# A change to a kernel

A Trainium2 kernel in raw Bass. Each change is traced through the code before it is run; then its result is given, and at the end why.

## The inputs

From the reference program:

~~~python
D_MODEL = 1024
BATCH = 1
SEQ = 256
DEPTH = 2
HEAD_DIM = 64
A_HEADS = 8
A_KV = 2
B_HEADS = 8
B_KV = 2
C_HEADS = 16
D_FF = 2816
GRID_W = 64
Q_BLOCK = 128
WINDOW = 128
NA_KH = 8
NA_KW = 16
ROPE_THETA = 10000.0
EPS = 1e-6
EVEN_IN = (A_HEADS + 2 * A_KV + B_HEADS + 2 * B_KV) * HEAD_DIM
EVEN_OUT = (A_HEADS + B_HEADS) * HEAD_DIM
ODD_IN = 3 * C_HEADS * HEAD_DIM
ODD_OUT = C_HEADS * HEAD_DIM
NEG_INF = -1e30
DEPTH_2 = 1
N_ATTN_HEADS = 8
ATTN_HEAD_DIM = 64
ATTN_WIDTH = N_ATTN_HEADS * ATTN_HEAD_DIM
N_REC_HEADS = 4
REC_HEAD_DIM = 128
REC_WIDTH = N_REC_HEADS * REC_HEAD_DIM
D_MIX = ATTN_WIDTH + REC_WIDTH
IN_COLS = 3 * ATTN_WIDTH + N_ATTN_HEADS + 4 * REC_WIDTH
CONV_WIDTH = 3
FOX_BLOCK = 128
HGRN_CHUNK = 64
LN_EPS = 1e-5
RMS_EPS = 1e-6
DEEPNORM_ALPHA = (2.0 * DEPTH_2) ** 0.25
DEEPNORM_BETA = (8.0 * DEPTH_2) ** -0.25
_drawn_inputs = setup_inputs
def setup_inputs(seed=0):
    out = dict(first_inputs(seed))
    for name, value in second_inputs(seed + 1).items():
        if name != "x":
            out[name + "_2"] = value
    return out
def setup_inputs(seed=0):
    import zlib
    import numpy as np
    out = dict(_drawn_inputs(seed))
    spreads = {}
    factors = {'a_q_norm': 6.509,
     'a_k_norm': 7.196,
     'b_sink': 8.0,
     'c_rel_bias': 3.087,
     'fox_f_bias_2': 4.666,
     'fox_norm_g_2': 3.433,
     'hgrn_norm_g_2': 6.089,
     'ln_mix_b_2': 2.846,
     'conv_b_2': 8.0,
     'ln_ffn_b_2': 2.737}
    for name, (base, spread) in spreads.items():
        noise = np.random.default_rng([zlib.crc32(name.encode()), seed]).standard_normal(out[name].shape)
        drawn = base * np.exp(spread * noise) if base else spread * noise
        out[name] = __import__('jax').numpy.asarray(drawn.astype(out[name].dtype))
    for name, factor in factors.items():
        out[name] = (out[name] * factor).astype(out[name].dtype)
    return out
~~~

## The kernel

This version passes the check below. Parts that the changes do not touch are left out, as marked.

~~~python
from contextlib import ExitStack
import numpy as np
import concourse.bass as bass
from concourse import mybir
F32 = mybir.dt.float32
F32R = mybir.dt.float32r
I32 = mybir.dt.int32
U32 = mybir.dt.uint32
ACT = mybir.ActivationFunctionType
ALU = mybir.AluOpType
AX_X = mybir.AxisListType.X
P = 128
# ... lines 13 to 15 left out
KC = DM // P
FF = 2816
UNIT = 2048
RING = 3
LOOKAHEAD = 2
FF_STEPS = FF // 256
# ... lines 22 to 34 left out
C_IDENT = 0
# ... lines 36 to 41 left out
C_N = C_LEVEL + 64 * len(LEVELS)
def constant_table():
# ... lines 44 to 75 left out
    for h in range(8):
        for part in range(2):
            t[64 * (h % 2) + 32 * part + h, C_FOX + h // 2] = 1
# ... lines 79 to 82 left out
def build(nc, io, out):
    ctx = ExitStack()
    with ctx:
# ... lines 86 to 93 left out
        raw = [sb(f"raw{n}", [P, UNIT]) for n in range(RING)]
        w_hi = [sb(f"w_hi{n}", [P, UNIT], F32R) for n in range(RING)]
        w_lo = [sb(f"w_lo{n}", [P, UNIT], F32R) for n in range(RING)]
# ... lines 97 to 103 left out
        consts = sb("consts", [P, C_N])
# ... lines 105 to 129 left out
        PS = ctx.enter_context(nc.psum_tensor("ps", [P, 8, 512], F32))
        ident = consts[:, C_IDENT:C_IDENT + P]
        def rope_tab(n, tb):
            at = C_ROPE + (n * TB + tb) * HD
            return consts[:, at:at + HD]
        win_mask = consts[:, C_WIN:C_WIN + TB * S]
        nb_mask = consts[:, C_NB:C_NB + S]
        causal_mask = consts[:, C_CAUSAL:C_CAUSAL + P + S]
        fox_pick = consts[:, C_FOX:C_FOX + 4]
        fox_col = [consts[:, C_FOX + 4 + n:C_FOX + 5 + n] for n in range(4)]
        mix_gain = consts[:, C_ROPE:C_ROPE + DM]
        wf = consts[:, C_NB:C_NB + 64].rearrange("p (k n) -> p k n", k=KC)
# ... lines 142 to 203 left out
        w_landed = [sem(f"w_landed{n}") for n in range(RING)]
        w_hi_ready = sem("w_hi_ready")
        w_lo_ready = sem("w_lo_ready")
        w_released = sem("w_released")
# ... lines 208 to 222 left out
        def split_hi(act, n, i=0):
            if isinstance(i, int) and n + 3 * i >= TOTAL_UNITS:
                return
            slot = n % RING
            act.wait_ge(w_landed[slot], 16 * i + 16 * loads(n))
            if n >= RING:
                act.wait_ge(w_released, 3 * i + (n - RING + 1))
            act.activation(w_hi[slot][:, :], raw[slot][:, :], ACT.Copy).then_inc(w_hi_ready, 1)
        def split_lo(dve, n, i=0):
            if isinstance(i, int) and n + 3 * i >= TOTAL_UNITS:
                return
            slot = n % RING
            dve.wait_ge(w_hi_ready, 3 * i + (n + 1))
            dve.tensor_tensor(w_lo[slot][:, :], raw[slot][:, :], w_hi[slot][:, :].bitcast(F32),
                              ALU.subtract).then_inc(w_lo_ready, 1)
        start_in = sem("start_in")
        start_hi = sem("start_hi")
# ... lines 240 to 250 stand in the diff
            dve.tensor_tensor(w_lo[0][:, f], raw[0][:, f], w_hi[0][:, f].bitcast(F32),
                              ALU.subtract).then_inc((start_lo, w_lo_ready)[part], 1)
        def load_start(sp, w):
            for part in range(2):
                rows = slice(part * DM // 2, (part + 1) * DM // 2)
                sp.dma_start(feat_view(raw[0])[:, 4 * part:4 * part + 4, :],
                             w[rows, 0:256].rearrange("(k p) n -> p k n", p=P)).then_inc((start_in, w_landed[0])[part], 16)
        def load_unit(sp, n, src, view, i=0):
            slot = n % RING
            if n >= RING:
                sp.wait_ge(w_lo_ready, 3 * i + (n - RING + 1))
            sp.dma_start(view(raw[slot]), src).then_inc(w_landed[slot], 16)
        def feat_view(w):
            return w[:, :].rearrange("p (k n) -> p k n", k=KC)
# ... lines 265 to 272 left out
        def load_ranges(sp, n, w, half, cols):
            slot = n % RING
            sp.wait_ge(w_lo_ready, n - RING + 1)
            for a, col in enumerate(cols):
                sp.dma_start(tok_view(raw[slot])[:, :, 256 * a:256 * a + 256],
                             w[half * 512:(half + 1) * 512, col:col + 256].rearrange("(k p) n -> p k n", p=P))\
                  .then_inc(w_landed[slot], 16)
        def down_src(w, row):
            return w[bass.ds(row, 256), :].rearrange("(k p) n -> p k n", p=P)
        def three(mm, o, ahi, alo, bhi, blo, first, last):
            mm(o, ahi, bhi, start=first, stop=False)
            mm(o, alo, bhi, start=False, stop=False)
            return mm(o, ahi, blo, start=False, stop=last)
        QUARTERS = [(0, 0), (1, 0), (0, 1), (1, 1)]
        def feat_unit(pe, n, bank, i=0, ready=None, between=None, parts=(0, 1)):
            slot = n % RING
            if 0 in parts:
                pe.wait_ge(w_lo_ready, 3 * i + (n + 1))
            for t in parts:
                if between is not None and t == 1:
                    between(pe)
                for k in range(KC):
                    if ready is not None and t == 0:
                        ready(pe, k)
                    a, b = feat_view(w_hi[slot]), feat_view(w_lo[slot])
                    last = three(pe.matmul, PS[:, bank, t * S:(t + 1) * S],
                                 a[:, k, t * P:(t + 1) * P], b[:, k, t * P:(t + 1) * P],
                                 h_hi[:, k, :], h_lo[:, k, :], k == 0, k == KC - 1)
            if 1 in parts:
                last.then_inc(w_released, 1)
        def feat_unit_first(pe, n, bank, norm):
# ... lines 304 to 306 left out
            else:
                pe.wait_ge(w_lo_ready, n + 1)
            a, b = feat_view(w_hi[slot]), feat_view(w_lo[slot])
            for half in range(2):
                if n == 0 and half == 1:
                    pe.wait_ge(w_lo_ready, 1)
                for t in range(2):
                    f = slice(t * P, (t + 1) * P)
                    for k in range(4 * half, 4 * half + 4):
                        if t == 0:
                            norm.ready(pe, k)
# ... lines 318 to 320 left out
                        last = pe.matmul(o, a[:, k, f], h_lo[:, k, :], start=False, stop=k == KC - 1,
                                         skip_group_check=True)
                    if norm.at and (half, t) == (0, 0):
                        norm.pe_turn(pe, 3)
            last.then_inc(w_released, 1)
        def wide_hi(pe, slot, t, bank, ks):
            a = feat_view(w_hi[slot])
            for k in ks:
                pe.matmul(PS[:, bank, :], a[:, k, t * P:(t + 1) * P], h_both[:, :, k, :],
                          start=k == 0, stop=False, skip_group_check=True)
        def wide_lo(pe, slot, t, bank, ks):
            b = feat_view(w_lo[slot])
            for k in ks:
                last = pe.matmul(PS[:, bank, 0:S], b[:, k, t * P:(t + 1) * P], h_hi[:, k, :],
                                 start=False, stop=k == KC - 1, skip_group_check=True)
            return last
        def wide_unit(pe, n, bank, i=0, between=None):
            slot = n % RING
            pe.wait_ge(w_hi_ready, 3 * i + (n + 1))
            for t in range(2):
                wide_hi(pe, slot, t, bank + t, range(KC))
            if between is not None:
                between(pe)
            pe.wait_ge(w_lo_ready, 3 * i + (n + 1))
            for t in range(2):
                last = wide_lo(pe, slot, t, bank + t, range(KC))
# ... lines 347 to 368 stand in the diff
            pe.wait_ge(w_lo_ready, n + 1)
            for half in range(2):
                norm.ready(pe, 4 * half)
                ks = range(4 * half, 4 * half + 4)
                for t in range(2):
                    wide_hi(pe, slot, t, t, ks)
                    last = wide_lo(pe, slot, t, t, ks)
                    if half == 0:
                        norm.pe_turn(pe, 2 + t)
            last.then_inc(w_released, 1)
        def feat_unit_halves(pe, n, bank, norm):
            slot = n % RING
            pe.wait_ge(w_lo_ready, n + 1)
            a, b = feat_view(w_hi[slot]), feat_view(w_lo[slot])
            for half in range(2):
                norm.ready(pe, 4 * half)
                for t in range(2):
                    f = slice(t * P, (t + 1) * P)
                    for k in range(4 * half, 4 * half + 4):
# ... lines 388 to 390 left out
                        last = pe.matmul(o, a[:, k, f], h_lo[:, k, :], start=False, stop=k == KC - 1,
                                         skip_group_check=True)
                    if half == 0:
                        norm.pe_turn(pe, 2 + t)
            last.then_inc(w_released, 1)
# ... lines 396 to 398 left out
        def tok_unit(pe, n, half, banks, ready=None, done=None, between=None, parts=(0, 1), src=None, off=0,
# ... lines 400 to 402 left out
            if 0 in parts:
                pe.wait_ge(w_lo_ready, n + 1)
            a, b = tok_view(w_hi[slot]), tok_view(w_lo[slot])
            for tb in parts:
                for pos, k in enumerate(order):
                    kk, at = 4 * half + k, 4 * half + pos
                    if ready is not None and tb == 0:
                        ready(pe, kk)
                    last = three(pe.matmul, PS[:, banks[tb], :],
                                 hi[:, kk - off, tb * P:(tb + 1) * P], lo[:, kk - off, tb * P:(tb + 1) * P],
                                 a[:, k, :], b[:, k, :], at == 0, at == KC - 1)
                if done is not None and tb == 0:
                    last.then_inc(done, 1)
                if between is not None and tb == 0:
                    between(pe)
            if 1 in parts:
                last.then_inc(w_released, 1)
        def tok_quarters(pe, n, banks, ready, src, pos, phase, order, done):
            slot = n % RING
            hi, lo = src
            if 0 in pos:
                pe.wait_ge(w_lo_ready, n + 1)
            a, b = tok_view(w_hi[slot]), tok_view(w_lo[slot])
            for tb in range(TB):
                for p in pos:
                    k, at = order[p], 4 * phase + p
                    if tb == 0:
                        ready(pe, 4 * phase + k)
                    last = three(pe.matmul, PS[:, banks[tb], :], hi[:, k, tb * P:(tb + 1) * P],
                                 lo[:, k, tb * P:(tb + 1) * P], a[:, k, :], b[:, k, :], at == 0, at == KC - 1)
                if tb == 0 and phase and 3 in pos:
                    last.then_inc(done, 1)
            if 3 in pos:
                last.then_inc(w_released, 1)
        def down_unit(pe, n, first, last_unit, i=0, between=None):
            hi, lo = (gu_last_hi, gu_last_lo) if last_unit else (gu_hi, gu_lo)
            slot = n % RING
            pe.wait_ge(w_lo_ready, 3 * i + (n + 1))
            a, b = down_view(w_hi[slot]), down_view(w_lo[slot])
            for q, (tb, half) in enumerate(QUARTERS):
                for k in range(2):
                    last = three(pe.matmul, PS[:, 4 + 2 * tb + half, :],
# ... lines 445 to 447 left out
                if last_unit and q < 3:
                    last.then_inc(bank_done, 1)
                    if between is not None:
                        between(pe, q)
            return last.then_inc(w_released, 1)
# ... lines 453 to 474 left out
        class LateNorm:
# ... lines 476 to 495 left out
            def pe_turn(self, pe, q):
                tb, half = QUARTERS[q]
                self.x_wait(pe, q)
                if self.banks[q] in self.banks[:q]:
                    pe.wait_ge(self.lo, 16 * self.at + 4 * self.banks.index(self.banks[q]) + 4)
                for k in range(4):
                    kk = 4 * half + k
                    m = pe.transpose(self.sums(q, k), X[:, tb, kk * P:(kk + 1) * P], ident)
                m.then_inc(self.turned, 1)
            def ready(self, pe, k):
                pe.wait_ge(self.lo, 16 * self.at + (5 + k if k < 4 else 9 + k))
            def act_square(self, act, q):
                tb, half = QUARTERS[q]
                self.x_wait(act, q)
                f = slice(half * 512, (half + 1) * 512)
                act.activation(XN[:, tb, f], X[:, tb, f], ACT.Square, scale=1.0 / 32.0,
                               accum_out=ss[:, 2 * half + tb:2 * half + tb + 1]).then_inc(self.square, 1)
            def act_hi(self, act, q):
                tb, half = QUARTERS[q]
                act.wait_ge(self.turned, 4 * self.at + q + 1)
                for k in range(4):
                    kk = 4 * half + k
                    m = act.activation(h_hi[:, kk, tb * P:(tb + 1) * P], self.sums(q, k), ACT.Copy,
# ... lines 519 to 526 left out
            def dve_lo(self, dve, q):
                tb, half = QUARTERS[q]
                dve.wait_ge(self.hi, 4 * self.at + q + 1)
                for k in range(4):
                    kk = 4 * half + k
                    at = slice(tb * P, (tb + 1) * P)
# ... lines 533 to 549 left out
            def pe_wide(self, pe):
                self.wait_rs(pe)
                for tb in range(TB):
                    m = pe.transpose(PS[:, self.wide_bank, tb * P:(tb + 1) * P], rs_tok[:, tb:tb + 1].to_broadcast([P, P]), ident)
                m.then_inc(self.wide_turned, 1)
            def act_wide(self, act):
                act.wait_ge(self.wide_turned, self.wides)
                act.activation(rs_wide[:, :], PS[:, self.wide_bank, 0:S], ACT.Copy).then_inc(self.wide_ready, 1)
# ... lines 558 to 561 left out
        class Norm:
# ... lines 563 to 570 left out
            def pe_turn(self, pe, q):
                tb, half = QUARTERS[q]
                pe.wait_ge(self.normed, self.at * 4 + q + 1)
                for k in range(4):
                    kk = 4 * half + k
                    m = pe.transpose(PS[:, self.banks[q], k * P:(k + 1) * P], self.src[:, tb, kk * P:(kk + 1) * P], ident)
                m.then_inc(self.turned, 1)
            def pe(self, pe, half=None):
                for q, tb, half in self.quarters(half):
# ... lines 580 to 582 left out
                    for k in range(4):
                        kk = 4 * half + k
                        m = pe.transpose(PS[:, self.banks[q], k * P:(k + 1) * P], self.src[:, tb, kk * P:(kk + 1) * P], ident)
                    m.then_inc(self.turned, 1)
            def ready(self, pe, k):
                if k in (0, 4):
                    pe.wait_ge(self.lo, self.at * 4 + (2 if k == 0 else 4))
            def act(self, act, half=None):
                for q, tb, half in self.quarters(half):
                    act.wait_ge(self.turned, self.at * 4 + q + 1)
                    act.activation(h_hi[:, 4 * half:4 * half + 4, tb * P:(tb + 1) * P],
                                   PS[:, self.banks[q], :].rearrange("p (k t) -> p k t", k=4), ACT.Copy)\
# ... lines 595 to 604 left out
        class Ffn:
# ... lines 606 to 625 left out
                u = self.u0
                if u:
                    load_unit(sp, u, feat_src(self.wg, 0), feat_view)
                load_unit(sp, u + 1, feat_src(self.wu, 0), feat_view)
                load_unit(sp, u + 2, feat_src(self.wg, 256), feat_view)
                load_unit(sp, u + 3, feat_src(self.wu, 256), feat_view)
                load_unit(sp, u + 4, down_src(self.wd, 0), down_view)
                with sp.Fori(0, FF_STEPS - 2) as i:
                    load_unit(sp, u + 5, feat_src(self.wg, i * 256 + 512), feat_view, i)
                    load_unit(sp, u + 6, feat_src(self.wu, i * 256 + 512), feat_view, i)
                    load_unit(sp, u + 7, down_src(self.wd, i * 256 + 256), down_view, i)
                load_unit(sp, u + 3 * FF_STEPS - 1, down_src(self.wd, FF - 256), down_view)
            def pe(self, pe, following=None):
                u = self.u0
                if self.conv:
# ... lines 641 to 647 stand in the diff
                pe.wait_ge(self.gulo_done, self.b + 1)
                down_unit(pe, u + 4, True, False)
                with pe.Fori(0, FF_STEPS - 2) as i:
                    self.up(pe, u + 5, 0, i, i + 2)
                    self.up(pe, u + 6, 1, i, i + 2)
                    pe.wait_ge(self.gulo_done, i + (self.b + 2))
                    down_unit(pe, u + 7, False, False, i)
                pe.wait_ge(self.gulo_done, self.b + FF_STEPS)
                def turns(pe, q):
                    if q:
                        following.pe_turn(pe, q - 1)
                down_unit(pe, u + 3 * FF_STEPS - 1, False, True, between=None if following is None else turns)
                if following is not None:
                    following.pe_turn(pe, 2)
            def up(self, pe, n, which, i, free, between=None):
# ... lines 663 to 665 left out
            def act_second_halves(self, act, which, at):
                act.wait_ge(w_released, self.u0 + 1 + which + at)
                o = (conv_u[:, which] if self.conv else (ffn_act, ffn_up)[which]).rearrange("p (t s) -> p t s", t=2)
                act.activation(o, PS[:, 2 * which:2 * which + 2, S:2 * S], ACT.Copy)                   .then_inc((self.gate_second, self.up_second)[which], 1)
# ... lines 670 to 697 left out
            def act_step(self, act, i, first):
# ... lines 699 to 720 left out
                last = isinstance(i, int) and i == FF_STEPS - 1
                split_first = not last
# ... lines 723 to 725 left out
                if not first and not last:
                    act.wait_ge(w_released, u + 3 * r + 5)
                hi = gu_last_hi if last else gu_hi[:, :, :]
                act.activation(hi, ffn_gu.rearrange("p (t s) -> p t s", t=2), ACT.Copy)\
# ... lines 730 to 739 left out
            def dve_step(self, dve, i, first):
# ... lines 741 to 766 left out
                last = isinstance(i, int) and i == FF_STEPS - 1
                split_first = not last
# ... lines 769 to 771 left out
                hi, lo = (gu_last_hi, gu_last_lo) if last else (gu_hi[:, :, :], gu_lo[:, :, :])
# ... lines 773 to 776 left out
            def dve(self, dve, then=None, following=None):
# ... lines 778 to 785 left out
                for q, (tb, half) in enumerate(QUARTERS):
                    if q == 3:
                        dve.wait_ge(w_released, self.u0 + 3 * FF_STEPS)
# ... lines 789 to 801 left out
        class OutProj:
            def __init__(self, name, w, ready, after, at, banks, alpha=None, src=None, passes=None):
                self.u0, self.w, self.ready, self.after, self.alpha = first_unit[name], w, ready, after, alpha
# ... lines 805 to 810 left out
            def pe(self, pe, j, following=None, parts=(0, 1)):
                half, c = divmod(j, 2)
                def turns(pe):
                    following.pe_turn(pe, 0)
                    following.pe_turn(pe, 1)
                src, off, order = (self.src, 0, (0, 1, 2, 3)) if self.passes is None else \
                    (self.passes[half][1], 0, (0, 2, 1, 3))
                tok_unit(pe, self.u0 + j, half, self.banks[c], ready=self.ready if c == 0 else None,
                         done=out_bank_done if half else None, between=None if following is None else turns,
                         parts=parts, src=src, off=off, order=order)
                if following is not None:
                    following.pe_turn(pe, 2)
            def pe_depth(self, pe, j, pos):
                phase, c = divmod(j, 2)
                hi, lo = self.passes[phase][1]
                at = slice(4 * phase, 4 * phase + 4) if phase else slice(0, 4)
                tok_quarters(pe, self.u0 + j, self.banks[c], self.ready, (hi[:, at], lo[:, at]), pos, phase,
# ... lines 828 to 830 left out
            def dve(self, dve, j, then=None, following=None, split=True):
# ... lines 832 to 836 left out
                for tb in range(TB):
                    if tb == 0:
                        dve.wait_ge(out_bank_done, self.done_before + c + 1)
                    else:
                        dve.wait_ge(w_released, self.u0 + j + 1)
# ... lines 842 to 852 left out
        class Proj:
# ... lines 854 to 893 left out
            def pe(self, pe, n, parts=(0, 1)):
# ... lines 895 to 898 left out
                ready = self.norm.ready if n < 2 and j == n else None
                def turn(pe):
                    self.norm.pe_turn(pe, 3)
# ... lines 902 to 907 left out
                elif isinstance(chunk, Proj.Feat):
                    feat_unit(pe, self.u0 + n, chunk.bank, ready=ready, parts=parts,
                              between=self.norm.pe_wide if self.feat_first and n == 1 else None)
                else:
                    tok_unit(pe, self.u0 + n, j, (chunk.bank, chunk.bank + 1), ready=ready, parts=parts,
# ... lines 913 to 917 left out
            def act(self, act, n, split=True):
# ... lines 919 to 926 left out
                if self.late and isinstance(chunk, Proj.Feat):
                    act.wait_ge(self.dve_out, c + 1)
                    act.activation(chunk.out, chunk.scaled, ACT.Copy).then_inc(self.act_out, 1)
                    return
                act.wait_ge(w_released, self.u0 + n + 1)
                if self.late:
                    self.norm.wait_rs(act)
                    for tb in range(1 if chunk.lo is None else TB):
                        m = act.activation(chunk.out[:, tb, :], src[:, tb, :], ACT.Copy, scale=rs_tok[:, tb:tb + 1])
                    m.then_inc(self.act_out, 1)
                elif chunk.lo is not None:
                    act.activation(chunk.out, src, ACT.Copy).then_inc(self.act_out, 1)
                else:
                    act.activation(chunk.out[:, 0, :], src[:, 0, :], ACT.Copy).then_inc(self.act_out, 1)
            def dve(self, dve, n, split=True):
# ... lines 942 to 946 left out
                dve.wait_ge(w_released, self.u0 + n + 1)
# ... lines 948 to 973 left out
        class Attention:
# ... lines 975 to 1047 left out
            def pe_turn(self, pe, g):
                pe.wait_ge(self.scaled, g + 1)
                self.pe_blocks(pe, g)
            def pe_blocks(self, pe, g):
# ... lines 1052 to 1056 left out
                for n, (kb, tb) in enumerate(blocks):
                    m = pe.transpose(bank[:, n * P:(n + 1) * P],
                                     self.p(g)[:, tb * S + kb * P:tb * S + (kb + 1) * P], ident)
# ... lines 1060 to 1077 left out
            def pe(self, pe, s):
                if 3 <= s <= self.n + 2:
                    self.pe_turn(pe, s - 3)
# ... lines 1081 to 1132 left out
            def act_scale(self, act, g):
                act.wait_ge(self.inverse, g + 1)
                for tb in range(TB):
                    p = self.p(g)[:, tb * S:(tb + 1) * S]
                    m = act.activation(p, p, ACT.Copy, scale=rinv[:, g, tb:tb + 1])
                m.then_inc(self.scaled, 1)
            def act_turned(self, act, g):
# ... lines 1140 to 1143 left out
                act.activation(hi[:, 0:n], bank[:, 0:n], ACT.Copy).then_inc(self.pt_hi_ready, 1)
# ... lines 1145 to 1151 left out
            def halves(self, pair):
                for a in range(2):
                    rows = slice(a * HD, (a + 1) * HD)
# ... lines 1155 to 1163 left out
            def act_out(self, act, pair):
                act.wait_ge(self.out_ready, 2 * pair + 2)
                if self.outs is not None:
                    hi, _, src = self.outs(pair)
                    act.activation(hi, src, ACT.Copy).then_inc(self.hi, 1)
                    return
                for rows, src in self.halves(pair):
                    m = act.activation(self.out_hi[rows, pair, :], src, ACT.Copy)
# ... lines 1172 to 1247 left out
            def ready(self, pe, k):
                if self.outs is not None:
                    half, c = divmod(k, 4)
                    pe.wait_ge(self.lo, 4 * half + 2 * (c % 2) + 2)
                else:
                    pe.wait_ge(self.lo, k + 1)
        class EvenTurn:
# ... lines 1255 to 1275 left out
            def unit_done(self, eng, n):
                eng.wait_ge(w_released, self.proj.u0 + n + 1)
            def act_banded_q(self, act):
                self.unit_done(act, 1)
                self.proj.norm.wait_rs(act)
                act.activation(even_q_raw[:, 1, :], PS[:, 7, :], ACT.Copy, scale=rs_tok[:, 1:2]).then_inc(self.banded_q_in, 1)
            def act_kv(self, act):
                self.unit_done(act, 3)
                for tb in range(TB):
                    act.activation(even_kv_raw[:, tb, :], PS[:, 4 + tb, :], ACT.Copy, scale=rs_tok[:, tb:tb + 1])\
                       .then_inc(self.kv_in, 1)
            def act_v(self, act):
                act.wait_ge(self.kv_in, TB)
                for twin in range(2):
                    act.activation(even_v_hi[:, :, :, twin], even_v_src, ACT.Copy).then_inc(self.v_hi, 1)
            def act_axial_q(self, act):
                self.unit_done(act, 5)
                act.wait_ge(self.rotated, 1)
                for tb in range(TB):
                    act.activation(even_q_raw[:, tb, :], PS[:, 6 + tb, :], ACT.Copy, scale=rs_tok[:, tb:tb + 1])\
# ... lines 1296 to 1303 left out
            def dve_banded_q(self, dve):
# ... lines 1305 to 1310 left out
                for half in range(2):
                    f, g = slice(32 * half, 32 * half + 32), slice(32 - 32 * half, 64 - 32 * half)
# ... lines 1313 to 1321 left out
            def pool_banded_q(self, pool):
# ... lines 1323 to 1327 left out
                for half in range(2):
                    f, g = slice(32 * half, 32 * half + 32), slice(32 - 32 * half, 64 - 32 * half)
# ... lines 1330 to 1332 left out
            def dve_banded_k(self, dve):
# ... lines 1334 to 1337 left out
                for tb in range(TB):
                    cos, sin = rope_tab(2, tb), rope_tab(3, tb)
                    dve.tensor_tensor(t1[:, tb], x[:, tb], cos.unsqueeze(1).to_broadcast([P, 2, HD]), ALU.mult)
                    for half in range(2):
                        f, g = slice(32 * half, 32 * half + 32), slice(32 - 32 * half, 64 - 32 * half)
# ... lines 1343 to 1352 left out
            def axial_products(self, eng, link, tb):
                eng.wait_ge(self.axial_q_in, tb + 1)
                t1, t2 = (z[:, tb, :].rearrange("p (h d) -> p h d", d=HD) for z in (rope_t1, rope_t2))
                for heads, x, part in ((slice(8, 10), even_kv_raw[:, tb, 0:128], 1), (slice(0, 8), even_q_raw[:, tb, :], 0)):
                    n = heads.stop - heads.start
                    x = x.rearrange("p (h d) -> p h d", d=HD)
                    cos, sin = gain_cos[:, tb, part], gain_sin[:, tb, part]
# ... lines 1360 to 1368 left out
            def tables(self, pool):
                pool.wait_ge(self.const, 32)
                for tb in range(TB):
                    for part in range(2):
                        pool.tensor_tensor(gain_cos[:, tb, part], rope_tab(0, tb), qk_gain[:, part], ALU.mult)
                        for half in range(2):
                            o, z = (y.rearrange("p (g a w) -> p g a w", a=2, w=16)[:, :, half, :]
                                    for y in (gain_sin[:, tb, part], rope_tab(1, tb)))
                            g = qk_gain[:, part].rearrange("p (g a w) -> p g a w", a=2, w=16)[:, :, 1 - half, :]
# ... lines 1378 to 1410 left out
            def pe_turn(self, pe, n):
                if n == 0:
                    pe.wait_ge(self.banded_q, 1)
                    pe.wait_ge(self.rotated, 1)
                elif n == 1:
                    pe.wait_ge(self.banded_k, 1)
                else:
                    pe.wait_ge(self.axial, TB)
                    pe.wait_ge(self.att.max_ready, 8)
                    pe.wait_ge(self.att.pt_lo_ready, 8)
                for slot in ((0, 1, 2, 3), (4,), (0, 1, 2, 3, 4))[n]:
                    bank = self.BANKS[slot // 2]
                    for tb in range(TB):
                        m = pe.transpose(PS[:, bank, (slot % 2) * S + tb * P:(slot % 2) * S + (tb + 1) * P],
                                         R[:, tb, slot * P:(slot + 1) * P], ident)
                    if slot % 2 or slot == 4:
                        m.then_inc(self.turned, 1)
            def groups(self, n):
                return [(3 * br + j, br, j) for br, j in (((0, 0), (0, 1)), ((0, 2),), ((1, 0), (1, 1), (1, 2)))[n]]
            def place(self, br, j):
                w = 2 if j < 2 else 1
                src = PS[:, self.BANKS[j], 0:w * S].rearrange("p (a s) -> p a s", a=w)
                at = slice(5 * br + 2 * j, 5 * br + 2 * j + w)
                return QK_hi[:, at, :], even_lo(at), src
            def act_turn(self, act, n):
                for at, br, j in self.groups(n):
                    hi, _, src = self.place(br, j)
                    act.wait_ge(self.turned, at + 1)
                    act.activation(hi, src, ACT.Copy).then_inc(self.act_read, 1)
# ... lines 1440 to 1457 left out
        def stats_of(dve, ready):
            def stats(q, tb, half):
                dve.wait_ge(ready, q + 1)
                dve.bn_stats(bn[:, tb, half, :], X[:, tb, half * 512:(half + 1) * 512]).then_inc(stats_done, 1)
            return stats
        def layer_norm(dve, at, g, b, rows_in, done, norm=None):
# ... lines 1464 to 1470 left out
            for tb, half in QUARTERS:
                f = slice(half * 512, (half + 1) * 512)
# ... lines 1473 to 1477 left out
        class FinalNorms:
# ... lines 1479 to 1486 left out
            def stats_of(self, dve, g_norm, rows_in):
                def stats(q, tb, half):
                    f = slice(half * 512, (half + 1) * 512)
# ... lines 1490 to 1495 left out
            def dve(self, dve, g, b, done, norm):
# ... lines 1497 to 1504 left out
                for tb, half in QUARTERS:
                    f = slice(half * 512, (half + 1) * 512)
# ... lines 1507 to 1513 left out
        class FoxGates:
# ... lines 1515 to 1529 left out
            def pool_load(self, pool):
                pool.wait_ge(bias_masked, 1)
                pool.dma_start(wf, io["w_in_2"][0, :, FA:FA + 8].rearrange("(k p) n -> p k n", p=P)).then_inc(self.wf_in, 16)
            def pool_zero(self, pool):
                pool.wait_ge(w_released, first_unit["ffn2_1"])
# ... lines 1535 to 1537 left out
            def act_wf(self, act):
                act.wait_ge(self.wf_in, 16)
                act.wait_ge(self.wf_zero, 1)
                act.activation(self.groups(wf_hi), self.source(), ACT.Copy).then_inc(self.wf_hi, 1)
# ... lines 1542 to 1546 left out
            def pe_gates(self, pe):
                pe.wait_ge(self.wf_lo, 1)
                n_emb.ready(pe, 4)
# ... lines 1550 to 1567 left out
            def pe_bias(self, pe, j, o):
                for tb, at in enumerate((0, S)):
                    n = (tb + 1) * P
                    for a in range(2):
                        rows = slice(64 * a, 64 * a + 40)
                        pe.matmul(o[a][:, at:at + n], fox_query[rows, tb * P:(tb + 1) * P], fox_key[rows, j, 0:n],
                                  start=tb == 0, stop=False, skip_group_check=True)
        class Recurrence:
# ... lines 1576 to 1617 left out
            def act_gates(self, act, fox, part):
                self.proj.wait_read(act, part + 1)
                f = slice(2 * part, 2 * part + 2)
                alink(act, act.activation(hg_d[:, f], hg_f[:, f], ACT.Abs))
                if part == 0:
# ... lines 1623 to 1650 left out
            def dve_diag(self, dve):
                dve.wait_ge(self.diag_done, 1)
                dve.wait_ge(self.read_done, 1)
                eye = ident.unsqueeze(1).to_broadcast([P, 4, P]).bitcast(U32)
# ... lines 1655 to 1723 left out
            def dve_level_read(self, dve, n):
# ... lines 1725 to 1729 left out
                mask = consts[:, C_LEVEL + 64 * n:C_LEVEL + 64 * (n + 1)].bitcast(U32)\
# ... lines 1731 to 1809 left out
        n_ffn1_0 = LateNorm(0, first_unit["ffn1_0"] + 1, 0, wides=1, **after_out)
# ... lines 1811 to 1825 left out
        def even_slot(g, slot, tokens):
            base = (g % 2) * HD
            return (QK_hi[base:base + HD, slot, tokens],
                    even_lo(slice(slot, slot + 1))[base:base + HD, 0, tokens])
        def even_q(g, tb):
            return even_slot(g, 5 * (g // 8) + (g % 8) // 2, slice(tb * P, (tb + 1) * P))
        def even_k(g):
            return even_slot(g, 5 * (g // 8) + 4, slice(0, S))
        def even_v(g, kb):
            return [z[:, 2 * kb + 1 - g // 8, g % 2].rearrange("p w d -> p (w d)") for z in (even_v_hi, even_v_lo)]
        def even_outs(pair):
            rows = slice((pair % 2) * HD, (pair % 2 + 1) * HD)
            hi, lo = (banded_hi, banded_lo) if pair < 4 else (h_hi[:, 4:8], h_lo[:, 4:8])
            c = (pair % 4) // 2
            at = slice(c, c + 3, 2)
# ... lines 1841 to 1844 left out
        def odd_slot(g, slot, tokens):
            rows = slice((g % 2) * HD, (g % 2 + 1) * HD)
            return QK_hi[rows, slot, tokens], odd_lo(slice(slot, slot + 1))[rows, 0, tokens]
        def fox_part(g, slot, lo, tokens):
            rows = slice((g % 2) * HD, (g % 2 + 1) * HD)
# ... lines 1850 to 1856 left out
        att_odd = Attention("att_odd", 16,
                            lambda g, tb: odd_slot(g, g // 2, slice(tb * P, (tb + 1) * P)),
                            lambda g: odd_slot(g, 8 + g // 2, slice(0, S)),
# ... lines 1860 to 1862 left out
        att_fox = Attention("att_fox", 8,
                            lambda g, tb: fox_part(g, 0, fox_q_lo, slice(tb * P, (tb + 1) * P)),
                            lambda g: fox_part(g, 4, fox_k_lo, slice(0, S)),
# ... lines 1866 to 1868 left out
        even_in = Proj("even_in", io["even_w_in"][0], n_mix_0,
                       [Tok(768, 6, 0, None), Tok(512, 4, 0, None, ranges=(512, 1280)), Tok(0, 6, 0, None)])
        even_turn = EvenTurn(even_in, att_even)
        def odd_qk(first, j, bank, free):
            at = slice(first + 2 * j, first + 2 * j + 2)
            return Feat((first // 8) * DM + j * 256, bank, free, QK_hi[:, at, :], odd_lo(at), odd_scaled(at))
        def odd_v(c, bank, free):
            f = slice(c * 512, (c + 1) * 512)
            return Tok(2 * DM + c * 512, bank, free, V_hi[:, :, f], odd_v_lo[:, :, f])
        odd_in = Proj("odd_in", io["odd_w_qkv"][0], n_mix_1,
                      [odd_qk(0, 0, 6, 0), odd_qk(8, 0, 7, 0), odd_qk(0, 1, 6, 1), odd_qk(8, 1, 7, 2), odd_v(0, 4, 0),
                       odd_qk(0, 2, 6, 3), odd_qk(8, 2, 7, 4), odd_v(1, 6, (6, 7)), odd_qk(0, 3, 6, 8), odd_qk(8, 3, 7, 8)])
        def rec_feat(col, j, bank, free, slot, lo=None):
            at = slice(slot + 2 * j, slot + 2 * j + 2)
# ... lines 1883 to 1885 left out
        rec_in = Proj("rec_in", io["w_in_2"][0], n_emb,
# ... lines 1887 to 1894 left out
        ffn1_0 = Ffn(0, "ffn1_0", io["ffn1_w_gate"][0], io["ffn1_w_up"][0], io["ffn1_w_down"][0], n_ffn1_0, n_mix_0.x_ready)
        even_out = OutProj("even_out", io["even_w_out"][0], att_even.ready, n_ffn2_0.x_ready, 0, ((6, 7), (5, 1)),
                           passes=((1, (banded_hi, banded_lo)), (0, (h_hi, h_lo))))
        ffn2_0 = Ffn(1, "ffn2_0", io["ffn2_w_gate"][0], io["ffn2_w_up"][0], io["ffn2_w_down"][0], n_ffn2_0, n_ffn1_1.x_ready)
        ffn1_1 = Ffn(2, "ffn1_1", io["ffn1_w_gate"][1], io["ffn1_w_up"][1], io["ffn1_w_down"][1], n_ffn1_1, n_mix_1.x_ready)
        odd_out = OutProj("odd_out", io["odd_w_out"][0], att_odd.ready, n_ffn2_1.x_ready, 1, ((6, 7), (0, 1)),
                          src=(QK_hi[:, 0:KC, :], T_r))
        ffn2_1 = Ffn(3, "ffn2_1", io["ffn2_w_gate"][1], io["ffn2_w_up"][1], io["ffn2_w_down"][1], n_ffn2_1, final_x)
        rec_proj = OutProj("rec_out", io["w_o_2"][0], n_gated.ready, mixed_x, 2, ((4, 5), (6, 7)), alpha=ALPHA)
        w_up = io["w_up_2"][0]
        conv_ffn = Ffn(4, "conv_ffn", w_up[:, 0:FF], w_up[:, FF:2 * FF], io["w_down_2"][0], n_conv, conv_x, conv=True)
        def start_fill(pe, count):
            for n in range(count):
                pe.transpose(PS[:, 7, 0:P], ident, ident)
# ... lines 1909 to 1951 left out
        ident_in = sem("ident_in")
        rows_in = sem("rows_in")
        rows_turned = sem("rows_turned")
        cols_ready = sem("cols_ready")
        sink_in = sem("sink_in")
        bias_in = sem("bias_in")
        bias_masked = sem("bias_masked")
        vec_in = sem("vec_in")
        vec2_in = sem("vec2_in")
        vec3_in = sem("vec3_in")
        out_stored = sem("out_stored")
        g_rows_in = sem("g_rows_in")
        g_turned = sem("g_turned")
        g_ready = sem("g_ready")
        g_rows = pt_sb[0:6 * KC, 1, 0, 0:P]
        conv_rows = pt_sb[0:44, 0, :, :].rearrange("p a b -> p (a b)").rearrange("p (a n) -> p a n", a=4)
# ... lines 1968 to 1976 stand in the diff
            even_in.sp(sp)
            even_out.sp(sp)
            ffn2_0.sp(sp)
            ffn1_1.sp(sp)
            odd_in.sp(sp)
            odd_out.sp(sp)
            ffn2_1.sp(sp)
            rec_in.sp(sp)
            rec_proj.sp(sp)
            conv_ffn.sp(sp)
            for q, (tb, half) in enumerate(QUARTERS):
                sp.wait_ge(out_x, q + 1)
                f = slice(half * 512, (half + 1) * 512)
                sp.dma_start(out[0, tb * P:(tb + 1) * P, f], X[:, tb, f]).then_inc(out_stored, 16)
            sp.wait_ge(out_stored, 16 * 4)
        @block.gpsimd
        def _(pool):
            def load_rel(part):
                for b in range(2):
                    src = bass.AP(tensor=io["c_rel_bias"].tensor, offset=8 * part * REL_H * REL_W + (5 - b) * REL_W - 48,
# ... lines 1997 to 2002 stand in the diff
            pool.dma_start(conv_rows[:, 3, :], io["conv_b_2"][0].rearrange("(k n) -> k n", n=P)).then_inc(rows_in, 16)
            pool.dma_start(sink[:, :], io["b_sink"][0].partition_broadcast(P)).then_inc(sink_in, 16)
            pool.memset(no_mask, 0.0).then_inc(even_turn.zeroed, 1)
            pool.memset(fbias[:, :], 0.0).then_inc(fox.zeroed, 1)
            pool.wait_ge(fox.zeroed, 1)
            for g in range(4):
                pool.dma_start(fbias[32 * g:32 * g + 8, :], io["fox_f_bias_2"][0].rearrange("(h a) -> h a", a=1))\
                    .then_inc(fox.bias_in, 16)
            pool.dma_start(qk_gain[:, 0], io["a_q_norm"][0].partition_broadcast(P)).then_inc(even_turn.const, 16)
            pool.dma_start(qk_gain[:, 1], io["a_k_norm"][0].partition_broadcast(P)).then_inc(even_turn.const, 16)
            pool.wait_ge(consts_in, 16)
            even_turn.tables(pool)
            for what, n in EVEN_GPSIMD:
                if what == "banded_q1":
# ... lines 2017 to 2026 left out
            pool.wait_ge(w_released, even_out.u0 + 2)
            pool.dma_start(mix_gain[:, 0:512], io["fox_norm_g_2"][0].partition_broadcast(P)).then_inc(gain_in, 16)
            pool.dma_start(mix_gain[:, 512:1024], io["hgrn_norm_g_2"][0].partition_broadcast(P)).then_inc(gain_in, 16)
            for part in range(2):
                if part:
                    load_rel(part)
                pool.wait_ge(bias_in, 16 * 2 * (part + 1))
                plink(pool, pool.tensor_scalar(rel_rows[:, :], rel_rows[:, :], 8.0, None, ALU.mult))
                for h in range(8):
                    for tb in range(TB):
                        row = rel_rows[:, REL_N * h + 2 * REL_W * (1 - tb):REL_N * (h + 1)]
                        row = bass.AP(tensor=row.tensor, offset=row.offset, ap=[list(row.ap[0]), [REL_W, 4], [1, GRID_W]])
                        m = pool.tensor_tensor(bias[:, 8 * part + h, tb, :].rearrange("p (a k) -> p a k", a=4), row,
                                               nb_mask.rearrange("p (a k) -> p a k", a=4), ALU.add)
                if part == 0:
# ... lines 2042 to 2051 left out
            pool.dma_start(rowvec[:, 0, :], io["final_norm"].partition_broadcast(P)).then_inc(vec_in, 16)
            pool.dma_start(rowvec[:, 1, :], io["ln_emb_g_2"].partition_broadcast(P)).then_inc(vec_in, 16)
            pool.dma_start(V[:, 0, :], io["ln_emb_b_2"].partition_broadcast(P)).then_inc(vec_in, 16)
# ... lines 2055 to 2058 left out
            pool.dma_start(rowvec[:, 1, :], io["ln_mix_b_2"][0].partition_broadcast(P)).then_inc(vec2_in, 16)
            rec_out.pool(pool)
            pool.wait_ge(att_fox.out_ready, 8)
            pool.dma_start(rowvec[:, 0, :], io["ln_mix_g_2"][0].partition_broadcast(P)).then_inc(vec2_in, 16)
            pool.wait_ge(n_conv.normed, 3 * 4)
            pool.dma_start(rowvec[:, 0, :], io["ln_ffn_g_2"][0].partition_broadcast(P)).then_inc(vec3_in, 16)
            pool.dma_start(rowvec[:, 1, :], io["ln_ffn_b_2"][0].partition_broadcast(P)).then_inc(vec3_in, 16)
            pool.wait_ge(vec3_in, 32)
        @block.scalar
        def _(act):
            for n, name in enumerate(("ffn1_norm", "mix_norm", "ffn2_norm")):
                act.dma_start(g_rows[16 * n:16 * (n + 1), :], io[name].rearrange("l (k p) -> (l k) p", p=P))\
                    .then_inc(g_rows_in, 16)
            act.wait_ge(ident_in, 16)
            act.activation(mv[:, :, 0], ident[:, 0:2], ACT.Copy)
            act.wait_ge(g_ready, 1)
# ... lines 2075 to 2081 stand in the diff
            ffn1_0.act(act)
            n_mix_0.act(act)
            act.wait_ge(sink_in, 16)
            for what, n in EVEN_SCALAR:
                if what == "split_hi":
                    split_hi(act, even_in.u0 + n)
                elif what == "banded_q1":
                    even_turn.act_banded_q(act)
                elif what == "kv":
                    even_turn.act_kv(act)
                elif what == "v":
                    even_turn.act_v(act)
                elif what == "axial_in":
                    even_turn.act_axial_q(act)
                elif what == "squares":
# ... lines 2097 to 2152 left out
        def _(dve):
# ... lines 2154 to 2156 left out
            for part in range(2):
                n_ffn1_0.dve_lo(dve, 2 * part)
                n_ffn1_0.dve_lo(dve, 2 * part + 1)
                split_lo_start(dve, part)
            split_lo(dve, 1)
            n_ffn1_0.dve_rs(dve)
# ... lines 2163 to 2232 left out
                    att_fox.dve_pair(dve, what, n)
                elif what == "fox_out":
                    rec_out.dve_fox(dve)
                elif what == "rec_sums":
                    rec_out.dve_sums(dve)
                elif what == "rec_out":
                    rec_out.dve(dve)
                elif what == "gated":
                    n_gated.dve(dve, half=n)
                elif what == "rec_proj":
                    rec_proj.dve(dve, n, stats_of(dve, mixed_x))
            layer_norm(dve, 1, rowvec[:, 0, :], rowvec[:, 1, :], vec2_in, n_conv.normed, n_conv)
            conv_ffn.dve(dve, stats_of(dve, conv_x))
            layer_norm(dve, 2, rowvec[:, 0, :], rowvec[:, 1, :], vec3_in, out_x)
# ... lines 2247 to 2258 stand in the diff
                    even_turn.pe_unit_ready(pe, n)
                    even_in.pe(pe, n, parts=(0, 1) if what == "unit" else (0,))
                elif what == "second":
                    even_in.pe(pe, n, parts=(1,))
                elif what == "rows":
                    pe.wait_ge(rows_in, 16 * 2)
                    for a in range(4):
                        m = pe.transpose(PS[:, 2, 44 * a:44 * (a + 1)], conv_rows[:, a, :],
                                         consts[0:44, C_IDENT:C_IDENT + 44])
                    m.then_inc(rows_turned, 1)
                elif what == "rope_turn":
                    even_turn.pe_turn(pe, n)
                elif what in ("scores", "turn", "values"):
                    if what == "scores":
# ... lines 2273 to 2306 left out
            n_emb.pe_turn(pe, 0)
            n_emb.pe_turn(pe, 1)
# ... lines 2309 to 2345 left out
            n_conv.pe_turn(pe, 0)
            n_conv.pe_turn(pe, 1)
# ... lines 2348 to 2353 left out
def kernel(**inputs):
# ... lines 2355 to 2359 left out
    arrays, io = {}, {}
    for name in _INS + ["consts"]:
        if name == "consts":
# ... lines 2363 to 2368 left out
        io[name] = nc.dram_tensor(f"in_{name}_dram", a.shape, _mybir.dt.from_np(a.dtype), kind="ExternalInput").ap()
    out = nc.dram_tensor("out_0_dram", (1, S, DM), F32, kind="ExternalOutput").ap()
    build(nc, io, out)
    r = _run(nc, [arrays], core_ids=[0])
    return r.results[0]["out_0_dram"]
~~~

## The check

Each version is built for the chip and then run in the instruction-level simulator with its race detector on. The run must end, and the outputs must be finite and agree with the reference within bounds. A version can fail by a data race, a semaphore race, a deadlock, NaN or inf, wrong values, a read of memory that it has not written, or a refusal by the build. The simulator fills memory that was never written with NaN and refuses most reads of bytes that still belong to an earlier tile. The race detector takes semaphore waits and drains, with what follows from them, as order. Queue order serves between TensorE's matmuls and transposes, except in the row-tile case below; on another engine it does not order a compute instruction's write after an earlier compute instruction's read, whatever the distance. It also counts as data races, when nothing orders them, two engines on one PSUM bank and 32-partition quadrant, reads included; two matmuls from different row tiles of one tiling mode into one bank and quadrant; and two Pool instructions in which different Q7 cores both read or both write the same 16 partitions, the cores being counted from each operand's start partition. A wait on an engine's compute instruction covers its earlier compute instructions. Most reads of SBUF or PSUM bytes last written under another tensor's name are refused, padding included.

## Change 1, to the kernel above

~~~diff
--- before.py
+++ after.py
@@ -240,11 +240,12 @@
         start_lo = sem("start_lo")
         def split_hi_start(act, part):
             f = slice(part * UNIT // 2, (part + 1) * UNIT // 2)
-            if part == 0:
-                act.wait_ge(start_in, 16)
-            else:
-                act.wait_ge(w_landed[0], 16)
-            act.activation(w_hi[0][:, f], raw[0][:, f], ACT.Copy).then_inc((start_hi, w_hi_ready)[part], 1)
+            act.wait_ge(start_in, 16)
+            act.activation(w_hi[0][:, f], raw[0][:, f], ACT.Copy).then_inc(start_hi, 1)
+        def split_hi_start_pool(pool, part):
+            f = slice(part * UNIT // 2, (part + 1) * UNIT // 2)
+            pool.wait_ge(w_landed[0], 16)
+            pool.tensor_copy(w_hi[0][:, f], raw[0][:, f]).then_inc(w_hi_ready, 1)
         def split_lo_start(dve, part):
             f = slice(part * UNIT // 2, (part + 1) * UNIT // 2)
             dve.wait_ge((start_hi, w_hi_ready)[part], 1)
@@ -347,22 +348,29 @@
             last.then_inc(w_released, 1)
         def wide_unit_first(pe, n, norm):
             slot = n % RING
-            if n == 0:
-                pe.wait_ge(start_lo, 1)
-            else:
-                pe.wait_ge(w_lo_ready, n + 1)
+            pe.wait_ge(w_lo_ready, n + 1)
             for half in range(2):
-                if n == 0 and half == 1:
-                    pe.wait_ge(w_lo_ready, 1)
                 ks = range(4 * half, 4 * half + 4)
                 for k in ks:
                     norm.ready(pe, k)
                     wide_hi(pe, slot, 0, 0, (k,))
                 wide_lo(pe, slot, 0, 0, ks)
-                if norm.at and half == 0:
+                if half == 0:
                     norm.pe_turn(pe, 3)
                 wide_hi(pe, slot, 1, 1, ks)
                 last = wide_lo(pe, slot, 1, 1, ks)
+            last.then_inc(w_released, 1)
+        def wide_unit_start(pe, norm):
+            for half in range(2):
+                ks = range(4 * half, 4 * half + 4)
+                pe.wait_ge((start_hi, w_hi_ready)[half], 1)
+                for k in ks:
+                    norm.ready(pe, k)
+                    wide_hi(pe, 0, 0, 0, (k,))
+                wide_hi(pe, 0, 1, 1, ks)
+                pe.wait_ge((start_lo, w_lo_ready)[half], 1)
+                for t in range(2):
+                    last = wide_lo(pe, 0, t, t, ks)
             last.then_inc(w_released, 1)
         def wide_unit_halves(pe, n, norm):
             slot = n % RING
@@ -641,7 +649,10 @@
                     wide_unit_halves(pe, u, self.norm)
                     self.up(pe, u + 1, 1, 0, None)
                 else:
-                    wide_unit_first(pe, u, self.norm)
+                    if u == 0:
+                        wide_unit_start(pe, self.norm)
+                    else:
+                        wide_unit_first(pe, u, self.norm)
                     self.up(pe, u + 1, 1, 0, None, between=self.norm.pe_wide)
                 self.up(pe, u + 2, 0, 0, 1)
                 self.up(pe, u + 3, 1, 0, 1)
@@ -1968,9 +1979,10 @@
         block = ctx.enter_context(nc.Block())
         @block.sync
         def _(sp):
-            sp.dma_start(ident, io["consts"][:, 0:P]).then_inc(ident_in, 16)
             for half in range(2):
                 f = slice(half * 512, (half + 1) * 512)
+                if half == 1:
+                    sp.dma_start(ident, io["consts"][:, 0:P]).then_inc(ident_in, 16)
                 sp.dma_start(X[:, :, f], io["x"][0, :, f].rearrange("(t p) n -> p t n", p=P)).then_inc(x_in[half], 16)
             load_start(sp, io["ffn1_w_gate"][0])
             ffn1_0.sp(sp)
@@ -1997,6 +2009,7 @@
                                   ap=[[1, GRID_W], [REL_H * REL_W, 8], [1, REL_N]])
                     pool.dma_start(rel_rows[b * GRID_W:(b + 1) * GRID_W, :].rearrange("p (h n) -> p h n", h=8), src)\
                         .then_inc(bias_in, 16)
+            split_hi_start_pool(pool, 1)
             pool.wait_ge(w_lo_ready, 4)
             pool.dma_start(consts[:, P:], io["consts"][:, P:C_N]).then_inc(consts_in, 16)
             pool.dma_start(conv_rows[:, 0:3, :], io["conv_w_2"][0].rearrange("a (k n) -> k a n", n=P)).then_inc(rows_in, 16)
@@ -2075,7 +2088,9 @@
             for part in range(2):
                 n_ffn1_0.act_hi(act, 2 * part)
                 n_ffn1_0.act_hi(act, 2 * part + 1)
-                split_hi_start(act, part)
+                if part == 0:
+                    split_hi_start(act, part)
+            act.wait_ge(w_hi_ready, 1)
             split_hi(act, 1)
             for q in range(4):
                 n_ffn1_0.act_square(act, q)
@@ -2247,12 +2262,13 @@
         @block.tensor
         def _(pe):
             pe.wait_ge(ident_in, 16)
+            for q in range(2):
+                n_ffn1_0.pe_turn(pe, q)
             pe.wait_ge(g_rows_in, 16 * 3)
             pe.transpose(PS[:, 6, 0:6 * KC], g_rows, consts[0:6 * KC, C_IDENT:C_IDENT + 6 * KC]).then_inc(g_turned, 1)
-            start_fill(pe, 12)
-            for q in range(4):
+            for q in range(2, 4):
                 n_ffn1_0.pe_turn(pe, q)
-            start_fill(pe, 16)
+            start_fill(pe, 14)
             ffn1_0.pe(pe, following=n_mix_0)
             for what, n in EVEN_TENSOR:
                 if what in ("unit", "first"):
~~~

### Trace

1. Hunks in order.
   - (a) `split_hi_start` keeps only its `start_in`/`start_hi` form. New `split_hi_start_pool` copies `raw[0]` to `w_hi[0]` on Pool and increments `w_hi_ready`.
   - (b) `wide_unit_first` loses its `n == 0` waits and the `norm.at` test. New `wide_unit_start` uses banks 0 and 1.
   - (c) `Ffn.pe` picks `wide_unit_start` for `u == 0`.
   - (d) SP loads `ident` after the first half of X.
   - (e) Pool calls the copy before `wait_ge(w_lo_ready, 4)`.
   - (f) ACT calls only part 0, then waits `w_hi_ready >= 1` before `split_hi(act, 1)`.
   - (g) PE turns q0 and q1 before the `g_rows` transpose (bank 6). The fills (bank 7) go from 12 and 16 to 14.

2. Does the Pool copy read landed bytes? `f` for part 1 is columns 1024:2048. `load_start` writes k 4..7 of `feat_view(raw[0])`, 256 columns each, which is also 1024:2048, and increments `w_landed[0]` by 16. The next load into slot 0 is unit 3, and it first waits `w_lo_ready >= 1`, so the value 16 can come from this DMA alone. Closed by `pool.wait_ge(w_landed[0], 16)`.

3. Is the operand legal for Pool? Both sides are SBUF, 128 partitions by 1024 fp32 elements, starting 4096 bytes into the row. The Trainium skill lists `tensor_copy` among GpSimd's memory operations, and only PSUM is barred to it. The output is F32R, a 4-byte type. Whether Pool's conversion rounds as ACT's does, the Trainium skill does not say. Numerically, DVE takes `raw - w_hi` from the stored high part, so the low part follows whatever high part Pool stores. This stays a small residual risk.

4. Could two engines incrementing `w_hi_ready` race? Pool takes it from 0 to 1. ACT's first increment is `split_hi(act, 1)`, placed after the new `act.wait_ge(w_hi_ready, 1)`. So ACT's 1 to 2 follows Pool's increment on every schedule. DVE's wait for 1 in `split_lo_start` and PE's wait for 1 can be met only by Pool; `wide_unit(1)` waits for 2, which means Pool and unit 1. Without that ACT wait the count could be 1 from unit 1; the line is there.

5. Are later rewrites of slot 0 ordered after Pool?
   - The load of unit 3 into `raw[0]` waits `w_lo_ready >= 1`. DVE makes that increment after `wait_ge(w_hi_ready, 1)`, so Pool's read has finished. ACT's part 0 read is covered because DVE waited on `start_hi` earlier in its queue.
   - ACT rewrites `w_hi[0]` for unit 3 after `w_released >= 1`. PE raises that after `wide_unit_start`, which waits on both `w_hi_ready` and `w_lo_ready`.
   - Pool and ACT write disjoint halves of `w_hi[0]`.

6. `wide_unit_start`, half 0.
   - PE waits `start_hi >= 1`; ACT's part 0 holds columns 0:1024, exactly k 0..3.
   - For k = 0..3 `norm.ready` waits `lo` at 5, 6, 7, 8, which is quarters 0 and 1 (8 increments).
   - `wide_hi` into bank 0 starts at k = 0 with `start=True`; bank 1 likewise in the second `wide_hi`.
   - After `start_lo >= 1`, `wide_lo` adds into columns 0:S of both banks, never with start.

   Half 1 waits `w_hi_ready >= 1`, then `lo` at 13..16, then `w_lo_ready >= 1`. k = 7 carries `stop`. Each bank gets eight high and eight low matmuls, and only the first in a bank clears bits. The order of high and low parts differs from before, but the sum is the same. One `w_released` increment remains.

7. Does `wide_unit_first` still serve its other callers? In the printed branch it is reached only when `u` is not 0, where `w_lo_ready >= n + 1` was already the wait. The unconditional `pe_turn(pe, 3)` equals the old behaviour where `norm.at` is nonzero. `LateNorm(0, ...)` for ffn1_0 goes to the new function, and all four of its turns are issued at the start of the PE program, so none is missed or doubled. The `at` values of the other norms are not printed.

8. Can PE's new order deadlock? ACT waits `g_ready`, which presumably follows `g_turned`; the DVE lines between are left out. PE now issues `pe_turn` 0 and 1 before the transpose that raises `g_turned`. In `pe_turn`, q = 0 has no earlier bank. For q = 1, `if self.banks[q] in self.banks[:q]` would wait `lo >= 4`, and that needs ACT. The wait exists only if banks[1] equals banks[0]; the bank list is left out. `OutProj.turns` issues turns 0 and 1 back to back, which fits distinct banks, though it does not prove them. `x_wait` is not printed in full; both of these turns read half 0 of X, loaded by the first DMA.

9. Could the later `g_rows` transpose overwrite a turned quarter in bank 6? In the old order, a turn 0 into bank 6 would have followed `g_turned` with no wait for the reader of the transposed rows. That would have raced in code that passes, so bank 6 is not banks[0]; with distinct banks the same holds for banks[1]. Fills into bank 7 likewise had no wait against ACT's reads of the turned quarters. The fill count changes only discarded writes.

10. The moved `ident` DMA: every early reader waits. PE begins with `pe.wait_ge(ident_in, 16)`, and ACT waits on it before reading `ident` into `mv`. SP issues the three loads without waits between them, so nothing is held back.

11. Chain over all engines at the start:
    - PE makes turns 0..3 and `g_turned`.
    - ACT does `act_hi` 0 and 1, part 0, then `act_hi` 2 and 3, then waits for Pool.
    - Pool waits only for SP's `w_landed[0]`, and no printed Pool instruction precedes its copy.
    - DVE does `dve_lo` 0 and 1, part 0, `dve_lo` 2 and 3, then part 1.
    - PE follows.

    No cycle appears. Pool's next `w_lo_ready >= 4` comes after its copy.

12. Weighing. The riskiest new access is Pool's write of half of `w_hi[0]` with its increment on a shared semaphore; `act.wait_ge(w_hi_ready, 1)` closes the semaphore side and `pe.wait_ge((start_hi, w_hi_ready)[half], 1)` the data side. What stays open is the left-out bank list and Pool's F32R output. No printed line gives a fault, so the forecast is a pass.

Verdict before the run: it passes the check (chance of passing: 85 in 100).

### Result

The version passed the check.

## Why change 1 passed

A near version failed with a semaphore race:

~~~text
SemaphoreRace: Activation (I-617) increments semaphore 103:w_hi_ready from 1 to 2 and is not ordered after PE (I-3797)'s wait for it >= 1, which can be met by Pool (I-396) (incremented it to 1) and also by this update: on hardware the wait may pass after either.
~~~

From that version to this one:

~~~diff
--- before.py
+++ after.py
@@ -2091,4 +2091,5 @@
                 if part == 0:
                     split_hi_start(act, part)
+            act.wait_ge(w_hi_ready, 1)
             split_hi(act, 1)
             for q in range(4):
~~~

The riskiest point is `w_hi_ready`, which two engines now increment. Pool raises it from 0 to 1 through `split_hi_start_pool`. ACT's first increment on it is `split_hi(act, 1)`, which waits only for its own slot's data and would otherwise be free to run before Pool's copy.

PE in `wide_unit_start` and DVE in `split_lo_start` both wait for 1, meaning that Pool's half of `w_hi[0]` is written. `act.wait_ge(w_hi_ready, 1)` makes ACT's increment follow Pool's, so only Pool's can bring the count to 1.

The near version differs by that one line. Its message names the Activation increment from 1 to 2, PE's wait for `>= 1`, and Pool's increment: the wait "can be met by Pool (I-396)" and "also by this update". That matches `pe.wait_ge((start_hi, w_hi_ready)[half], 1)` in half 1, likely, since the message gives only ids. On hardware PE could then read columns 1024:2048 of `w_hi[0]` before Pool wrote them (not run on a chip).

The deciding rule comes from the message: an increment that a wait did not count, but that could also meet it, must be ordered after that wait or after the increments that it counted. In the kernel before the change ACT made both increments itself.

The trace in hindsight. The forecast was right. Step 4 decided it: it saw that "Without that ACT wait the count could be 1 from unit 1", which is the fault the near version met. The recounts hold: `lo` 5 to 8 and 13 to 16, eight high and eight low matmuls per bank, and unit 3 waiting for `w_lo_ready >= 1`.

Steps 8 and 9 rested on left-out lines: the bank list, and the guess that bank 6 is not the bank of turn 0 or 1. The pass settles in the simulator that this startup order neither deadlocks nor races, and that Pool's F32R copy builds and agrees within bounds. It says nothing about Pool's rounding on a chip.

To carry over. When one increment of a counting semaphore moves to another engine, check that the remaining engine's next increment is ordered after it or after every wait for the lower value; otherwise a wait for the lower value can be met by the wrong increment.
